# A change to a kernel

A Trainium2 kernel in Tile for eight cores. Each change is traced through the code before it is run; then its result is given, and at the end why.

## The inputs

From the reference program:

~~~python
D_MODEL = 2048
BATCH = 1
SEQ = 256
DEPTH = 1
GRID_W = 64
CTX_LEN = 256
N_MOD = 9
D_FF = 5504
A_HEADS = 8
A_HEAD_DIM = 128
A_DIM = A_HEADS * A_HEAD_DIM
A_CHUNK = 128
ROWS_PER_CHUNK = A_CHUNK // GRID_W
SSD_HEADS = 16
SSD_HEAD_DIM = 64
SSD_DIM = SSD_HEADS * SSD_HEAD_DIM
SSD_GROUPS = 2
SSD_HPG = SSD_HEADS // SSD_GROUPS
SSD_STATE = 128
SSD_CHUNK = 128
CONV_W = 5
XBC_DIM = SSD_DIM + 2 * SSD_GROUPS * SSD_STATE
MIX_DIM = A_DIM + SSD_DIM
IN_COLS = 2 * A_DIM + SSD_DIM + XBC_DIM + 2 * SSD_HEADS
EPS = 1e-6
kernel_name = 'hybrid_gmlp_ssd_macaron_prefix_block'
_first_inputs = setup_float32
_narrow_inputs = setup_float32
~~~

The reference program's inputs, by name, type and shape, before any split over the cores:

~~~text
x: bfloat16 [1, 256, 2048]
c: bfloat16 [1, 2048]
ctx: bfloat16 [1, 256, 2048]
c_ctx: bfloat16 [2048]
w_mod: bfloat16 [1, 2048, 18432]
b_mod: bfloat16 [1, 18432]
norm_ffn1: bfloat16 [1, 2048]
ffn1_w_gate: bfloat16 [1, 2048, 5504]
ffn1_w_up: bfloat16 [1, 2048, 5504]
ffn1_w_down: bfloat16 [1, 5504, 2048]
norm_mix: bfloat16 [1, 2048]
w_in: bfloat16 [1, 2048, 4640]
conv_w: bfloat16 [1, 5, 1536]
conv_b: bfloat16 [1, 1536]
dt_bias: bfloat16 [1, 2, 16]
a_log: bfloat16 [1, 2, 16]
d_skip: bfloat16 [1, 16]
ssd_norm_g: bfloat16 [1, 1024]
gmlp_norm_g: bfloat16 [1, 1024]
gmlp_norm_b: bfloat16 [1, 1024]
gmlp_w_s: bfloat16 [1, 8, 128, 128]
gmlp_b_s: bfloat16 [1, 8, 128]
w_out: bfloat16 [1, 2048, 2048]
norm_ffn2: bfloat16 [1, 2048]
ffn2_w_gate: bfloat16 [1, 2048, 5504]
ffn2_w_up: bfloat16 [1, 2048, 5504]
ffn2_w_down: bfloat16 [1, 5504, 2048]
norm_final: bfloat16 [2048]
~~~

## The kernel

This version passes the check below. Parts that the changes do not touch are left out, as marked.

~~~python
from contextlib import ExitStack
import concourse.bass as bass
import concourse.tile as tile
from concourse import mybir
BF = mybir.dt.bfloat16
U16 = mybir.dt.uint16
F32 = mybir.dt.float32
AF = mybir.ActivationFunctionType
OP = mybir.AluOpType
AX = mybir.AxisListType
ALL = ("core_a", "core_b", "hbm")
EPS = 1e-6
D = 2048
FF = 688
NSEM = 40
def input_shard_spec():
    return {
        "x": (None, None, ALL),
        "ctx": (None, None, ALL),
        "norm_ffn1": (None, ALL),
        "norm_mix": (None, ALL),
        "norm_ffn2": (None, ALL),
# ... lines 23 to 39 left out
def kernel(tc, ins, outs):
    nc = tc.nc
    with (
        tc.sbuf_pool(name="sb", bufs=1) as sb,
        tc.sbuf_pool(name="dn", bufs=1) as dn,
        tc.psum_pool(name="ps", bufs=1) as ps,
    ):
        with tc.manual_schedule(), ExitStack() as stack:
            _body(tc, nc, ins, outs[0], sb, ps, dn, stack)
def _body(tc, nc, ins, out, sb, ps, dn, stack):
    V, S, G, T, Y = nc.vector, nc.scalar, nc.gpsimd, nc.tensor, nc.sync
    def t(shape, dtype, name, **kw):
        return sb.tile(shape, dtype, name=name, **kw)
    doff = [0]
    def td(shape, dtype, name):
        n = 1
        for z in shape[1:]:
            n *= z
        n = (n * (2 if dtype == BF else 4) + 31) // 32 * 32
        o = doff[0]
        doff[0] += n
        assert doff[0] <= 24576, (name, doff[0])
        return dn.tile(shape, dtype, name=name, offset=o)
    def keep_warm(n, src):
        pw = ps.tile([128, 256], F32, name="warm", tag="tr", bufs=2)
        for _ in range(n):
            T.matmul(pw[:], idb[:], src, start=True, stop=True)
    def pmm(shape=(128, 512), dtype=F32, name="mm"):
        return ps.tile(list(shape), dtype, name=name, tag="mm", bufs=4)
    def psm(shape, dtype=F32, name="sm"):
        return ps.tile(list(shape), dtype, name=name, tag="sm", bufs=2)
    def ptr(shape, dtype=BF, name="tr"):
        return ps.tile(list(shape), dtype, name=name, tag="tr", bufs=2)
    SS0 = [t([128, 8, 2], F32, f"SS0{w}") for w in range(2)]
    H = [t([128, 8, 516], BF, f"H{j}") for j in range(2)]
    RS = [[t([128, 8, 256 + 4 * h], BF, f"RS{h}{j}") for j in range(2)] for h in range(2)]
    XG = [[H[j][:, :, 258:514] for j in range(2)], [H[j][:, :, 0:256] for j in range(2)]]
    SSQ = [t([128, 8, 2], F32, f"SSQ{h}") for h in range(2)]
    SH3 = t([128, 8, 4], BF, "SH3")
    SH6 = t([128, 8, 4], BF, "SH6")
    VST = t([128, 8, 4], F32, "VST")
    SSG = t([128, 8, 2], F32, "SSG")
    SSQ2 = t([128, 8, 2], F32, "SSQ2")
    shared = [*SS0, *H, *RS[0], *RS[1], *SSQ, SH3, SH6, VST, SSG, SSQ2]
    A2 = [H[0][:, :, 0:256], H[0][:, :, 258:514], H[1][:, :, 0:256], H[1][:, :, 258:514], RS[0][0][:], RS[0][1][:]]
    AO, SO = RS[0]
    X2G = [RS[1][0][:, :, 0:256], RS[1][1][:, :, 0:256]]
    FIN = RS[1]
    cc = stack.enter_context(tc.collective(replica_groups=[list(range(8))], shared_outs=[z[:] for z in shared], sems=NSEM))
    chain = []
    def dep(a, b):
        tc.add_manual_dep(a.ins, b.ins.name, mybir.DependencyInfo(mybir.DependencyClass.Sync, mybir.DependencyReason.DATA), reason="order")
    def ld(out_, in_, after=None, lag=3):
        i = Y.dma_start(out=out_, in_=in_)
        if len(chain) >= lag:
            dep(i, chain[-lag])
        if after is not None:
            dep(i, after)
        chain.append(i)
        return i
    def ld3(dst, src, n, after=None):
        step = 16 // n
        for k in range(0, 16, step):
            ld(dst[:, k : k + step], src[:, k : k + step], after)
    stA = t([128, 8, 256], BF, "stA", tag="snd", bufs=2)
    stB = t([128, 8, 256], BF, "stB", tag="snd", bufs=2)
    xtok = stA[:, 0:4, :]
    crow = t([32, 128], BF, "crow")
    prow = t([64, 128], BF, "prow")
    V.memset(prow[:], 0.0)
    wrm = t([128, 16], F32, "wrm")
    V.memset(wrm[:], 0.0)
    S.dma_start(out=xtok[:, 0:2, :], in_=ins["x"][0].rearrange("(b p) d -> p b d", p=128))
    pid = Y.partition_id()
    G.dma_start(out=crow[0:16, :], in_=ins["c"][0].rearrange("(k p) -> k p", p=128))
    G.dma_start(out=crow[16:32, :], in_=ins["c_ctx"].rearrange("(k p) -> k p", p=128))
    S.activation(wrm[:], wrm[:], AF.Silu)
    gate1 = t([128, 16, FF], BF, "gate1", tag="gate")
    up1 = t([128, 16, FF], BF, "up1", tag="up")
    gv1 = ins["ffn1_w_gate"][0].rearrange("(kb p) n -> p kb n", p=128)
    alg = t([128, 4], BF, "alg")
    pidg = G.partition_id()
    pidv = V.partition_id()
    bm = ins["b_mod"][0].rearrange("(k n) -> k n", k=9)
    wmv = ins["w_mod"][0].rearrange("(kb p) n -> p kb n", p=128)
    def load_wmod(k, after=None, halves=None):
        if halves is not None:
            for q in range(2):
                ld(halves[q], wmv[:, 8 * q : 8 * q + 8, bass.ds(pid * 256 + k * 2048, 256)], after)
            return halves
        wm = sb.tile([128, 16, 256], BF, name=f"wm{k}", tag="wm", bufs=2)
        ld3(wm, wmv[:, :, bass.ds(pid * 256 + k * 2048, 256)], 2, after)
        return wm
    wm = {}
    wm[1] = load_wmod(1)
    Y.dma_start(out=prow[18:20, :], in_=ins["norm_ffn1"][0].rearrange("(j p) -> j p", p=128))
    Y.dma_start(out=alg[:], in_=ins["a_log"][0].rearrange("a b -> (a b)").partition_broadcast(128))
    uv1 = ins["ffn1_w_up"][0].rearrange("(kb p) n -> p kb n", p=128)
    gv2 = ins["ffn2_w_gate"][0].rearrange("(kb p) n -> p kb n", p=128)
    uv2 = ins["ffn2_w_up"][0].rearrange("(kb p) n -> p kb n", p=128)
    def load_w(wt, src):
        for a, b in ((0, 344), (344, FF)):
            ld3(wt[:, :, a:b], src[:, :, a:b], 2)
    idf = t([128, 128], F32, "idf")
    onf = t([128, 128], F32, "onf")
    LE = t([128, 128], F32, "LE")
    GE = t([128, 128], F32, "GE")
    LT = t([128, 128], F32, "LT")
    GT = t([128, 128], F32, "GT")
# ... lines 149 to 159 left out
    def late_params():
# ... lines 161 to 164 left out
        G.dma_start(out=prw2[8:9, :], in_=ins["gmlp_norm_b"][:, :])
        grp = pidg // 4
        coff = [pidg * 128, grp * 128 + 1024, grp * 128 + 1280]
        for i in range(3):
            G.dma_start(out=prw2[10 + 6 * i : 15 + 6 * i, :], in_=ins["conv_w"][0][:, bass.ds(coff[i], 128)])
            G.dma_start(out=prw2[15 + 6 * i : 16 + 6 * i, :], in_=ins["conv_b"][:, bass.ds(coff[i], 128)])
        for h in range(2):
            G.dma_start(out=dsk[64 * h : 64 * h + 64, :], in_=ins["d_skip"][:, h : h + 1].partition_broadcast(64))
# ... lines 173 to 185 left out
    if True:
        nsem = [0]
        def bcast(dst, src, pattern="R p f -> S p R f", a2a=False):
            sem = cc.sems[nsem[0]]
            nsem[0] += 1
            kw = {"rearrange": pattern} if a2a else {"repeat": pattern}
            inc = cc.remote_dma_broadcast_einops(dst, src, remote_sem=sem, **kw)
            cc.wait_inc(sem, inc, acquire=[dst])
        def rstd_cols(dst, src_sum, n, scale):
            G.tensor_scalar(dst, src_sum, scale, EPS, op0=OP.mult, op1=OP.add)
            G.tensor_tensor(out=dst, in0=dst, in1=mhalf[:, 0:n], op=OP.pow)
        ssq0 = t([128, 4], F32, "ssq0")
        junk = t([128, 256], F32, "junk")
        def stream_stats(w):
            for i in range(2 * w, 2 * w + 2):
                q_ = S.activation(junk[:], xtok[:, i, :], AF.Square, accum_out=ssq0[:, i : i + 1])
            bcast(SS0[w][:], ssq0[:, 2 * w : 2 * w + 2])
            return q_
        def stream_cols(w):
            p_ = ptr([128, 2, 256])
            for j in range(2):
                for i in range(2):
                    T.transpose(p_[:, j, i * 128 : i * 128 + 128], xtok[:, 2 * w + i, j * 128 : j * 128 + 128], idb[:])
            V.tensor_copy(xT[:, :, 256 * w : 256 * w + 256], p_[:])
# ... lines 210 to 224 left out
        def early_columns():
            p_ = ptr([128, 64])
            T.transpose(p_[:], prow[:], idb[0:64, 0:64])
            V.tensor_copy(pcol[:, 0:20], p_[:, 0:20])
        bmc = pcol[:, 0:18].rearrange("p (j k) -> p k j", j=2)
        modc = t([128, 9, 2, 2], F32, "modc")
        def mod_done(k, pm):
            V.tensor_tensor(out=modc[:, k], in0=pm[:], in1=bmc[:, k, :].unsqueeze(2).to_broadcast([128, 2, 2]), op=OP.add)
# ... lines 233 to 246 left out
        def scale_cols(i, k):
            V.tensor_scalar(Ac[:, i], modc[:, k], 1.0, None, op0=OP.add)
            g = pcol[:, 18 + 2 * i : 20 + 2 * i]
            V.tensor_tensor(out=Ac[:, i], in0=Ac[:, i], in1=g.unsqueeze(2).to_broadcast([128, 2, 2]), op=OP.mult)
        rc0 = t([128, 4], F32, "rc0")
        def normalise(w):
            rs0 = t([128, 2], F32, "rs0", bufs=2)
            V.tensor_reduce(out=rs0[:], in_=SS0[w][:].rearrange("p r f -> p f r"), axis=AX.X, op=OP.add)
            rstd_cols(rc0[:, 2 * w : 2 * w + 2], rs0[:], 2, 1.0 / D)
            for i in range(2 * w, 2 * w + 2):
                V.tensor_scalar(xn[:, i, :], xtok[:, i, :], rc0[:, i : i + 1], None, op0=OP.mult)
            p_ = ptr([128, 2, 256])
            for j in range(2):
                for i in range(2):
                    T.transpose(p_[:, j, i * 128 : i * 128 + 128], xn[:, 2 * w + i, j * 128 : j * 128 + 128], idb[:])
            return p_
# ... lines 263 to 272 left out
        hs = [[stB[:, 4 + 2 * w + j, :] for j in range(2)] for w in range(2)]
        def modulate(w, src):
            for j in range(2):
                i = V.tensor_scalar(hs[w][j], src[j], Ac[:, 0, j, w : w + 1], modc[:, 0, j, w : w + 1], op0=OP.mult, op1=OP.add)
                bcast(XG[1 - w][j], hs[w][j])
            return i
# ... lines 279 to 288 left out
        def tail_pack(gt, ut, nm):
            tl = t([128, 16, 112], BF, nm, tag="tailw")
            G.memset(tl[:, :, 48:64], 0.0)
            G.tensor_copy(tl[:, :, 0:48], gt[:, :, 640:688])
            G.tensor_copy(tl[:, :, 64:112], ut[:, :, 640:688])
            return tl
# ... lines 295 to 298 left out
        def act1_of(f):
            return act1[:, f, :] if f < 5 else act1t[:]
        def kblocks():
            return [(j, R) for j in range(2) for R in range(8)]
        HS = [slice(256, 512), slice(0, 256)]
        HW = [1, 0]
        def glu1(h, f, gs, us, n):
            sg = t([128, 256], F32, "sg", tag="k2", bufs=2)
            S.activation(sg[0:n, :], gs, AF.Silu)
            V.tensor_tensor(out=act1_of(f)[0:n, HS[h]], in0=us, in1=sg[0:n, :], op=OP.mult)
        def gu1_pair(h):
            pq4 = [pmm([128, 256]) for _ in range(4)]
            for i, wt in enumerate((gate1, up1)):
                ko = [[(j, R) for R in range(8)] for j in range(2)] if i == 0 else [[(j, R) for R in range(4 * q, 4 * q + 4) for j in range(2)] for q in range(2)]
                for q in range(2):
                    for f in range(2):
                        for n, (j, R) in enumerate(ko[q]):
                            T.matmul(pq4[2 * f + i][:], wt[:, 2 * R + j, f * 128 : f * 128 + 128], XG[h][j][:, R, :], start=q == 0 and n == 0, stop=q == 1 and n == 7)
            for f in range(2):
                glu1(h, f, pq4[2 * f][:], pq4[2 * f + 1][:], 128)
        def gu1_f(h, f, mid=None):
            pg, pu = pmm([128, 256]), pmm([128, 256])
            for wt, pp in ((gate1, pg), (up1, pu)):
                if wt is up1 and mid is not None:
                    mid()
                for n, (j, R) in enumerate(kblocks()):
                    T.matmul(pp[:], wt[:, 2 * R + j, f * 128 : f * 128 + 128], XG[h][j][:, R, :], start=n == 0, stop=n == 15)
            glu1(h, f, pg[:], pu[:], 128)
        def gu1_trio(h, mid):
            pl = [[pmm([128, 256]) for _ in range(3)], None]
            for i, wt in enumerate((gate1, up1)):
                if i:
                    pl[1] = [psm([128, 256]), psm([128, 256]), pmm([128, 256])]
                for q in range(2):
                    for f in range(2, 5):
                        for n, (j, R) in enumerate((j, R) for R in range(4 * q, 4 * q + 4) for j in range(2)):
                            T.matmul(pl[i][f - 2][:], wt[:, 2 * R + j, f * 128 : f * 128 + 128], XG[h][j][:, R, :], start=q == 0 and n == 0, stop=q == 1 and n == 7)
                        if i and q:
# ... lines 337 to 339 left out
        def gu1_tail(h):
            pt = pmm([128, 256])
            for n, (j, R) in enumerate(kblocks()):
                T.matmul(pt[0:112, :], tail1[:, 2 * R + j, :], XG[h][j][:, R, :], start=n == 0, stop=n == 15)
            glu1(h, 5, pt[0:48, :], pt[64:112, :], 48)
# ... lines 345 to 351 left out
        def context_input():
            pcx = normalise(1)
            V.tensor_copy(xnT[:, :, 256:512], pcx[:])
            return modulate(1, [xnT[:, j, 256:512] for j in range(2)])
        mids = []
        gu1_trio(1, lambda: mids.append(context_input()))
# ... lines 358 to 369 left out
        wdt = t([128, 16, 32], BF, "wdt")
        wi = t([128, 5, 16, 128], BF, "wi")
        IXS, IB, IC, IZ, IU = range(5)
        o1, o2, o3 = 2048, 3072, 4608
        ld(wdt[:], wiv[:, :, o3 : o3 + 32])
        ld3(wv[:, :, 0:128], wiv[:, :, bass.ds(pid * 128 + 1024, 128)], 2)
        ld3(wi[:, IB], wiv[:, :, bass.ds(grpy * 128 + (o2 + 1024), 128)], 2)
        gate2 = t([128, 16, FF], BF, "gate2", tag="gate")
        up2 = t([128, 16, FF], BF, "up2", tag="up")
        def later_columns():
            p_ = ptr([128, 64])
            T.transpose(p_[:], prw2[:], idb[0:64, 0:64])
            V.tensor_copy(pcol[:, 20:46], p_[:, 2:28])
            for i in range(3):
                for tap in range(5):
                    G.tensor_scalar(cdg[:, i, tap, :], idf[:], pcol[:, 28 + 6 * i + tap : 29 + 6 * i + tap], None, op0=OP.mult)
            V.tensor_copy(dskf[:], dsk[:])
            V.tensor_scalar(ddg[:], idb[:], dskf[:], None, op0=OP.mult)
            p_ = ptr([128, 128])
            T.transpose(p_[:], wsr[:], idb[:])
            V.tensor_copy(wsT[:], p_[:])
        def spatial_bias():
            pw = psm([128, 128])
            T.matmul(pw[:], onb[:], wsT[:], start=True, stop=True)
            V.scalar_tensor_tensor(T2[:], pw[:], pcol[:, 26:27], bsr[:], op0=OP.mult, op1=OP.add)
        def half_bias():
            for i in range(3):
                V.tensor_scalar(hcb[:, i : i + 1], pcol[:, 33 + 6 * i : 34 + 6 * i], 0.5, None, op0=OP.mult)
        cdg = t([128, 3, 5, 128], BF, "cdg")
        dskf = t([128, 1], F32, "dskf")
        ddg = t([128, 128], BF, "ddg")
        wsT = t([128, 128], BF, "wsT")
        T2 = t([128, 128], F32, "T2")
        hcb = t([128, 3], F32, "hcb")
        G2 = t([128, 2, 2], F32, "G2")
        x1 = [[t([128, 256], F32, f"x1_{h}{j}") for j in range(2)] for h in range(2)]
        sq = [[t([128, 256], BF, f"sq_{h}{j}") for j in range(2)] for h in range(2)]
        def down1(h, j):
            snd = t([128, 8, 256], BF, "snd", bufs=2)
            for s2 in range(4):
                if j == 0 and s2 == 0:
                    pds = [pmm([128, 256]) for _ in range(2)]
                    last = 4 if h == 0 else 5
                    early = [f for f in range(6) if f != last]
                    for f, q in [(f, q) for q in range(2) for f in early] + [(last, 0), (last, 1)]:
                        T.matmul(pds[q][:], d1[:, f, 256 * q : 256 * q + 128], act1_of(f)[:, HS[h]], start=f == 0, stop=f == last)
                    V.tensor_copy(snd[:, 0, :], pds[0][:])
                    S.copy(snd[:, 1, :], pds[1][:])
                    continue
                pd = pmm([128, 2, 256])
                for q in range(2):
                    blk = 2 * (2 * s2 + q) + j
                    for f in range(6):
                        T.matmul(pd[:, q, :], d1[:, f, blk * 128 : blk * 128 + 128], act1_of(f)[:, HS[h]], start=f == 0, stop=f == 5)
                if s2 % 2 == 0:
                    V.tensor_copy(snd[:, 2 * s2 : 2 * s2 + 2, :], pd[:])
                else:
                    S.copy(snd[:, 2 * s2 : 2 * s2 + 2, :], pd[:])
            bcast(RS[h][j][:, :, 0:256], snd[:], "R p S f -> S p R f", a2a=True)
        def resid1(h, j):
            w = HW[h]
            pr = t([128, 256], F32, "rsum", tag="k1", bufs=4)
            V.tensor_reduce(out=pr[:], in_=RS[h][j][:, :, 0:256].rearrange("p r f -> p f r"), axis=AX.X, op=OP.add)
            V.scalar_tensor_tensor(x1[h][j][:], pr[:], G2[:, j, w : w + 1], xT[:, j, HS[h]], op0=OP.mult, op1=OP.add)
            xg = t([128, 256], BF, "xg", bufs=2)
            V.tensor_scalar(xg[:], x1[h][j][:], Ac[:, 1, j, w : w + 1], None, op0=OP.mult)
            bcast(XG[h][j], xg[:])
            S.activation(sq[h][j][:], x1[h][j][:], AF.Square)
        def resid1b(h):
            pq = psm([128, 2])
            for tb in range(2):
                for j in range(2):
                    T.matmul(pq[:, tb : tb + 1], sq[h][j][:, tb * 128 : tb * 128 + 128], onb[:, 0:1], start=j == 0, stop=j == 1)
            sqs = t([128, 2], F32, "sqs", bufs=2)
            i = V.tensor_copy(sqs[:], pq[:])
            bcast(SSQ[h][:], sqs[:])
            return i
        gu1_pair(0)
        down1(1, 0)
        down1(1, 1)
        mod_cols(2)
        wm[3] = load_wmod(3)
        mod_cols(4)
        ld3(wi[:, IC], wiv[:, :, bass.ds(grpy * 128 + (o2 + 1280), 128)], 2)
        ld3(wi[:, IXS], wiv[:, :, bass.ds(pid * 128 + o2, 128)], 2)
        wm[5] = load_wmod(5)
        ld3(wi[:, IU], wiv[:, :, bass.ds(pid * 128, 128)], 2)
        ld3(wi[:, IZ], wiv[:, :, bass.ds(pid * 128 + o1, 128)], 2)
        later_columns()
        half_bias()
# ... lines 460 to 465 left out
        for d_ in range(2):
            V.tensor_copy(wv[:, :, 128 + 2 * d_ : 130 + 2 * d_], wdt[:, :, bass.ds(pidv * 2 + 16 * d_, 2)])
        wm[7] = load_wmod(7, halves=[RS[1][q][:, :, 0:256] for q in range(2)])
        def shift3():
            mod_cols(3)
            s3 = t([128, 4], BF, "s3")
            V.tensor_copy(s3[:], modc[:, 3].rearrange("p j w -> p (j w)"))
            bcast(SH3[:], s3[:])
        gu1_f(0, 3, shift3)
        def row_diag(rc, n, nm):
            dg = t([128, n, 128], F32, "dg" + nm, tag="k2" if n > 2 else "k1", bufs=2 if n > 2 else 4)
            for i in range(n):
                V.tensor_scalar(dg[:, i, :], idf[:], rc[:, i : i + 1], None, op0=OP.mult)
            return dg
        def row_bcast(dg, n, outs_):
            pb_ = psm([128, n, 128])
            for i in range(n):
                T.matmul(pb_[:, i, :], onf[:], dg[:, i, :], start=True, stop=True)
            for o, sc in outs_:
                if sc is None:
                    S.copy(o, pb_[:].rearrange("p a b -> p (a b)"))
                else:
                    S.activation(o, pb_[:].rearrange("p a b -> p (a b)"), AF.Copy, scale=sc)
        def sum_cores(src, n, nm):
            o = t([128, n], F32, nm)
            V.tensor_reduce(out=o[:], in_=src.rearrange("p r f -> p f r"), axis=AX.X, op=OP.add)
            return o
        rcol = [None, None]
        rball = t([128, 512], F32, "rball")
        def mixstats(h):
            sm_ = sum_cores(SSQ[h][:], 2, f"ssum{h}")
            rcol[h] = t([128, 2], F32, f"rcol{h}")
            rstd_cols(rcol[h][:], sm_[:], 2, 1.0 / D)
        def mixrow(h, dg):
            row_bcast(dg, 2, [(rball[:, 256 * HW[h] : 256 * HW[h] + 256], None)])
        resid1b(1)
        gu1_tail(0)
        gu1_f(0, 4)
        mixstats(1)
        dgm1 = row_diag(rcol[1], 2, "m1")
        load_w(gate2, gv2)
        down1(0, 0)
        mixrow(1, dgm1)
        bwi = t([128, 5, 2], F32, "bwi")
        def shift_cols(i):
            pb = psm([128, 2])
            for n, (j, R) in enumerate(kblocks()):
                T.matmul(pb[:], wi[:, i, 2 * R + j, :], SH3[:, R, 2 * j : 2 * j + 2], start=n == 0, stop=n == 15)
            V.tensor_copy(bwi[:, i, :], pb[:])
        for j in range(2):
            V.tensor_copy(H[j][:, :, 256:258], SH3[:, :, 2 * j : 2 * j + 2])
        shift_cols(IB)
        bv = t([128, 132], F32, "bv")
        bdc = t([128, 4], F32, "bdc")
        pb = psm([128, 4])
        for n, (j, R) in enumerate(kblocks()):
            T.matmul(pb[:], SH3[:, R, 2 * j + 1 : 2 * j + 2].to_broadcast([128, 128]), wv[:, 2 * R + j, 128:132], start=n == 0, stop=n == 15)
        V.tensor_tensor(out=bdc[:], in0=pb[:], in1=dtb[:], op=OP.add)
        pb = psm([128, 132])
        for n, (j, R) in enumerate(kblocks()):
            T.matmul(pb[:], SH3[:, R, 2 * j : 2 * j + 1].to_broadcast([128, 128]), wv[:, 2 * R + j, :], start=n == 0, stop=n == 15)
        V.tensor_copy(bv[:], pb[:])
        V.tensor_tensor(out=bv[:, 128:132], in0=bv[:, 128:132], in1=dtb[:], op=OP.add)
        shift_cols(IXS)
        hbz = t([128, 1], F32, "hbz")
        down1(0, 1)
        resid1(0, 0)
        def proj(i):
            pp = ps.tile([128, 257], F32, name="pz", tag="tr", bufs=2) if i == IZ else pmm([128, 257])
            for n, (j, R) in enumerate(kblocks()):
                T.matmul(pp[:], wi[:, i, 2 * R + j, :], H[j][:, R, 0:257], start=n == 0, stop=n == 15)
            if i == IZ:
                V.tensor_scalar(hbz[:], pp[:, 256:257], 0.5, None, op0=OP.mult)
            else:
                V.tensor_copy(bwi[:, i, 0:1], pp[:, 256:257])
            return pp
        def proj2(i, mid=None):
            pp = pmm([128, 512])
            for n, (j, R) in enumerate(kblocks()):
                if n == 8 and mid is not None:
                    mid()
                T.matmul(pp[:].rearrange("p (w n) -> p w n", w=2), wi[:, i, 2 * R + j, :], H[j][:, R, :].rearrange("p (w n) -> p w n", w=2)[:, :, 0:256], start=n == 0, stop=n == 15)
            return pp
        def pad(pp, i):
            tmp = t([128, 256], F32, "ctmp", bufs=2)
            V.tensor_tensor(out=tmp[:], in0=pp[:, 0:256], in1=rball[:, 0:256], op=OP.mult)
            pt_ = t([128, 2, 260], BF, "cpad", bufs=2)
            G.memset(pt_[:, 0, 0:2], 0.0)
            G.memset(pt_[:, 0, 258:260], 0.0)
            V.tensor_scalar(pt_[:, 0, 2:258], tmp[:], bwi[:, i, 0:1], None, op0=OP.add)
            return pt_
        def pad2(pp, i):
            tmp = t([128, 512], F32, "ctmp2", tag="k2", bufs=2)
            V.tensor_tensor(out=tmp[:], in0=pp[:], in1=rball[:], op=OP.mult)
            pt_ = t([128, 2, 260], BF, "cpad", bufs=2)
            G.memset(pt_[:, :, 0:2], 0.0)
            G.memset(pt_[:, :, 258:260], 0.0)
            if i == IXS:
                S.activation(pt_[:, 0, 2:258], tmp[:, 0:256], AF.Identity, bias=bwi[:, i, 0:1])
            else:
                V.tensor_scalar(pt_[:, 0, 2:258], tmp[:, 0:256], bwi[:, i, 0:1], None, op0=OP.add)
            V.tensor_scalar(pt_[:, 1, 2:258], tmp[:, 256:512], bwi[:, i, 1:2], None, op0=OP.add)
            return pt_
        def silu_tanh(dst, src, hbias):
            th = t([128, 256], F32, "th", bufs=2)
            hf = t([128, 256], F32, "hf", tag="k1", bufs=4)
            S.activation(th[:], src, AF.Tanh, bias=hbias, scale=0.5)
            S.activation(hf[:], src, AF.Identity, bias=hbias, scale=0.5)
            V.scalar_tensor_tensor(dst, th[:], 1.0, hf[:], op0=OP.add, op1=OP.mult)
        def conv(pt_, i):
            pc = pmm([128, 256])
            for tap in range(5):
                T.matmul(pc[:], cdg[:, i, tap, :], pt_[:, 0, tap : tap + 256], start=tap == 0, stop=tap == 4)
            o = td([128, 256], BF, f"cv{i}")
            silu_tanh(o[:], pc[:], hcb[:, i : i + 1])
            return o
        def conv2(pt_, i):
            pc = pmm([128, 512])
            for tap in range(5):
                T.matmul(pc[:].rearrange("p (w n) -> p w n", w=2), cdg[:, i, tap, :], pt_[:, :, tap : tap + 256], start=tap == 0, stop=tap == 4)
            return pc
        def silu2(pc, i):
            o = td([128, 512], BF, f"cv{i}")
            for w in range(2):
                ws = slice(256 * w, 256 * w + 256)
                S.activation(o[:, ws], pc[:, ws], AF.Silu, bias=pcol[:, 33 + 6 * i : 34 + 6 * i])
            return o
        def tokmajor(src):
            p__ = ptr([128, 4, 128])
            for tb in range(4):
                T.transpose(p__[:, tb, :], src[:, tb * 128 : tb * 128 + 128], idb[:])
            return p__
        def softplus_a(raw, h):
            dts = t([128, 2, 4], F32, f"dts{h}")
            S.activation(dts[:], raw[:], AF.Softplus)
            a = t([128, 2, 4], F32, f"aa{h}")
            V.tensor_tensor(out=a[:], in0=dts[:], in1=negA[:].unsqueeze(1).to_broadcast([128, 2, 4]), op=OP.mult)
            return dts, a
        rawx = t([128, 2, 4], F32, "rawx")
        gvt = td([128, 2, 128], F32, "gvt")
        vst = t([128, 4], F32, "vst")
        pv = []
        for tb in range(2):
            pp = pmm([128, 132])
            for n, (j, R) in enumerate(kblocks()):
                T.matmul(pp[:], XG[1][j][:, R, tb * 128 : tb * 128 + 128], wv[:, 2 * R + j, :], start=n == 0, stop=n == 15)
            pv.append(t([128, 132], F32, "pv", bufs=2))
            V.scalar_tensor_tensor(pv[tb][:], pp[:], rcol[1][:, tb : tb + 1], bv[:], op0=OP.mult, op1=OP.add)
            V.tensor_copy(rawx[:, tb, :], pv[tb][:, 128:132])
        dtx, ax = softplus_a(rawx, 1)
        resid1(0, 1)
        pC = proj(IC)
        ptC = pad(pC, IC)
        E = [td([128, 4, 128], BF, f"E{c}") for c in range(2)]
        EA = [td([128, 4, 128], BF, f"EA{c}") for c in range(2)]
        pe = psm([128, 5, 4])
        T.matmul(pe[:, 0:2, 0:2], LE[:], ax[:, :, 0:2], start=True, stop=True)
        T.matmul(pe[:, 0:2, 2:4], GE[:], ax[:, :, 2:4], start=True, stop=True)
        T.matmul(pe[:, 2:4, :], onf[:], ax[:], start=True, stop=True)
        T.matmul(pe[:, 4, 0:2], GT[:], ax[:, 0, 0:2], start=True, stop=True)
        T.matmul(pe[:, 4, 2:4], LT[:], ax[:, 1, 2:4], start=True, stop=True)
        pacs = []
        for c in range(2):
            pac = pmm([128, 4, 128])
            pacs.append(pac)
            for i in range(4):
                T.matmul(pac[:, i, :], ax[:, c, i : i + 1].to_broadcast([128, 128]), (LE if i < 2 else GE)[:], start=True, stop=True)
        acol = t([128, 2, 4], F32, "acol")
        V.tensor_copy(acol[:], pe[:, 0:2, :])
        dwx = t([128, 3, 4], F32, "dwx")
        S.activation(dwx[:], pe[:, 2:5, :], AF.Exp)
        dx, wx = dwx[:, 0:2, :], dwx[:, 2, :]
        for c in range(2):
            sg_ = t([128, 4, 128], F32, "seg", tag="k2", bufs=2)
            for i in range(4):
                V.tensor_scalar(sg_[:, i, :], pacs[c][:, i, :], acol[:, c, i : i + 1], 0.0, op0=OP.subtract, op1=OP.min)
            S.activation(EA[c][:], pacs[c][:], AF.Exp)
            S.activation(E[c][:], sg_[:], AF.Exp)
        def mask_decays():
            for c in range(2):
                for i in range(4):
                    V.scalar_tensor_tensor(E[c][:, i, :], E[c][:, i, :], dtx[:, c, i : i + 1], (LE if i < 2 else GE)[:], op0=OP.mult, op1=OP.mult)
        for d_ in range(2):
            V.tensor_tensor(out=wx[:, 2 * d_ : 2 * d_ + 2], in0=wx[:, 2 * d_ : 2 * d_ + 2], in1=dtx[:, d_, 2 * d_ : 2 * d_ + 2], op=OP.mult)
        pu = proj(IU)
        sqc = resid1b(0)
        wo = t([128, 16, 256], BF, "wo", tag="wm", bufs=2)
        ld3(wo, ins["w_out"][0].rearrange("(kb p) n -> p kb n", p=128), 2, sqc)
        h6 = [t([128, 8, 256], BF, "h6", tag="snd", bufs=2) for _ in range(2)]
        wm[6] = load_wmod(6, halves=[z[:] for z in h6])
        load_w(up2, uv2)
        cx = conv(ptC, IC)
        mixstats(0)
        for tb in range(2):
            S.activation(gvt[:, tb, :], pv[tb][:, 0:128], AF.Gelu, accum_out=vst[:, 2 * tb : 2 * tb + 1])
            S.activation(junk[:, 0:128], gvt[:, tb, :], AF.Square, accum_out=vst[:, 2 * tb + 1 : 2 * tb + 2])
        bcast(VST[:], vst[:])
        pz = proj(IZ)
        ut = t([128, 256], F32, "ut", tag="k1", bufs=4)
        V.tensor_tensor(out=ut[:], in0=pu[:, 0:256], in1=rball[:, 0:256], op=OP.mult)
        gu = td([128, 256], F32, "gu")
        S.activation(gu[:], ut[:], AF.Gelu, bias=bwi[:, IU, 0:1])
        zt = t([128, 256], F32, "zt", tag="k1", bufs=4)
        V.tensor_tensor(out=zt[:], in0=pz[:, 0:256], in1=rball[:, 0:256], op=OP.mult)
        dgm0 = row_diag(rcol[0], 2, "m0")
        zs = td([128, 256], F32, "zs")
        raw = t([128, 2, 4], F32, "rawc")
        for tb in range(2):
            pp = psm([128, 4])
            for n, (j, R) in enumerate(kblocks()):
                T.matmul(pp[:], XG[0][j][:, R, tb * 128 : tb * 128 + 128], wv[:, 2 * R + j, 128:132], start=n == 0, stop=n == 15)
            V.scalar_tensor_tensor(raw[:, tb, :], pp[:], rcol[0][:, tb : tb + 1], bdc[:], op0=OP.mult, op1=OP.add)
        silu_tanh(zs[:], zt[:], hbz[:])
        zsg = td([128, 256], F32, "zsg")
        EC = [td([128, 4, 128], BF, f"EC{c}") for c in range(2)]
# ... lines 681 to 683 left out
        we = t([128, 2, 4], F32, "wec")
        pX = proj2(IXS, lambda: mixrow(0, dgm0))
        V.tensor_scalar(zsg[:], zs[:], pcol[:, 24:25], None, op0=OP.mult)
        vs = sum_cores(VST[:], 4, "vsum")
        mu = t([128, 2], F32, "mu")
        var = t([128, 2], F32, "var")
# ... lines 690 to 692 left out
        V.tensor_tensor(out=m2[:], in0=mu[:], in1=mu[:], op=OP.mult)
# ... lines 694 to 699 left out
        for tb in range(2):
            V.tensor_scalar(vn[:, tb, :], gvt[:, tb, :], mu[:, tb : tb + 1], rv[:, tb : tb + 1], op0=OP.subtract, op1=OP.mult)
        ptX = pad2(pX, IXS)
        we2 = [t([128, 2, 4], F32, f"we2{c}") for c in range(2)]
        def ctx_decays():
            pe = psm([128, 2, 4])
            for tb in range(2):
                T.matmul(pe[:, tb, 0:2], GT[:], ac[:, tb, 0:2], start=True, stop=tb == 1)
                if tb == 0:
                    T.matmul(pe[:, tb, 0:2], onf[:], ac[:, 1, 0:2], start=False, stop=True)
                T.matmul(pe[:, tb, 2:4], LT[:], ac[:, tb, 2:4], start=True, stop=tb == 0)
                if tb == 1:
                    T.matmul(pe[:, tb, 2:4], onf[:], ac[:, 0, 2:4], start=False, stop=True)
            S.activation(we[:], pe[:], AF.Exp)
            S.activation(wrm[:, 1:2], wrm[:, 0:1], AF.Silu)
        pB = proj2(IB, ctx_decays)
        pcX = conv2(ptX, IXS)
        cvX = silu2(pcX, IXS)
        ptB = pad2(pB, IB)
        pm_ = pmm([128, 256])
        for tb in range(2):
            T.matmul(pm_[:, tb * 128 : tb * 128 + 128], vn[:, tb, :], wsT[:], start=True, stop=True)
        pcB = conv2(ptB, IB)
        cvB = silu2(pcB, IB)
        V.tensor_tensor(out=we[:], in0=we[:], in1=dtc[:], op=OP.mult)
        for c in range(2):
            own, far = slice(2 * c, 2 * c + 2), slice(2 - 2 * c, 4 - 2 * c)
            V.tensor_copy(we2[c][:, :, own], we[:, :, own])
            V.tensor_tensor(out=we2[c][:, :, far], in0=we[:, :, far], in1=dx[:, 1 - c, far].unsqueeze(1).to_broadcast([128, 2, 2]), op=OP.mult)
        sT = t([128, 256], F32, "sT", tag="k1", bufs=4)
        for tb in range(2):
            V.scalar_tensor_tensor(sT[:, tb * 128 : tb * 128 + 128], pm_[:, tb * 128 : tb * 128 + 128], pcol[:, 25:26], T2[:], op0=OP.mult, op1=OP.add)
        ao = t([128, 256], BF, "ao")
        V.tensor_tensor(out=ao[:], in0=sT[:], in1=gu[:], op=OP.mult)
        bcast(AO[:], ao[:])
        pxt = tokmajor(cvX)
        xtk = td([128, 2, 128], BF, "xtk")
# ... lines 737 to 756 left out
        M = E
        pPs = []
        def b_products():
            pbt = tokmajor(cvB)
            S.copy(btk[:], pbt[:])
            for c in range(2):
                tk = slice(c * 128, c * 128 + 128)
                pPs.append(psm([128, 128]))
                T.matmul(pPs[c][:], cvB[:, tk], cx[:, tk], start=True, stop=True)
        pm7 = mod_cols(7, new=pmm, late=True, between=b_products)
        for c in range(2):
            pP = pPs[c]
            if c:
                pP = t([128, 128], F32, "pPs", tag="k1", bufs=4)
                S.copy(pP[:], pPs[c][:])
            (G if c else V).tensor_tensor(out=E[c][:], in0=E[c][:], in1=pP[:].unsqueeze(1).to_broadcast([128, 4, 128]), op=OP.mult)
        mod_done(7, pm7)
        scale_cols(2, 7)
        x1A = [td([128, 256], F32, f"x1A{j}") for j in range(2)]
        SP = [td([128, 4, 64], BF, f"SP{c}") for c in range(2)]
        for c in range(2):
            far = slice(2 - 2 * c, 4 - 2 * c)
            pS = pmm([128, 4, 64])
            for tb in range(2):
                T.matmul(pS[:].rearrange("p a b -> p (a b)"), btk[:, 2 + tb, :], xw[c][:, tb].rearrange("p a b -> p (a b)"), start=tb == 0, stop=tb == 1)
                if tb == 0:
                    T.matmul(pS[:, far, :].rearrange("p a b -> p (a b)"), btk[:, 1 - c, :], xwx[:, far, :].rearrange("p a b -> p (a b)"), start=False, stop=False)
            S.copy(SP[c][:], pS[:])
        yT = [pmm([128, 128], name=f"yT{c}") for c in range(2)]
        def y_skip(c):
            for hh in range(2):
                T.matmul(yT[c][64 * hh : 64 * hh + 64, :], ddg[:, 64 * hh : 64 * hh + 64], cvX[:, c * 128 : c * 128 + 128], start=True, stop=False)
        def y_local(c, last):
            for hh in range(2):
                for d_ in range(2):
                    T.matmul(yT[c][64 * hh : 64 * hh + 64, :], xtk[:, c, 64 * hh : 64 * hh + 64], M[c][:, 2 * d_ + hh, :], start=False, stop=last and d_ == 1)
        def y_state(c, last):
            for hh in range(2):
                for d_ in range(2):
                    T.matmul(yT[c][64 * hh : 64 * hh + 64, :], SP[c][:, 2 * d_ + hh, :], EC[c][:, 2 * d_ + hh, :], start=False, stop=last and d_ == 1)
        y_skip(0)
        y_skip(1)
        y_local(0, False)
        y_state(0, True)
        y_state(1, False)
        y_local(1, True)
        yo = t([128, 256], BF, "yo")
        for c in range(2):
            tk = slice(c * 128, c * 128 + 128)
            V.tensor_tensor(out=yo[:, tk], in0=yT[c][:], in1=zsg[:, tk], op=OP.mult)
        bcast(SO[:], yo[:])
        yz = td([128, 256], F32, "yz")
        for c in range(2):
            tk = slice(c * 128, c * 128 + 128)
            V.tensor_tensor(out=yz[:, tk], in0=yT[c][:], in1=zs[:, tk], op=OP.mult)
        ysq = t([128, 256], BF, "ysq")
        S.activation(ysq[:], yz[:], AF.Square)
        pa = [pmm([128, 256], name=f"pa{j}") for j in range(2)]
        def attn_out(j):
            for R in range(8):
                T.matmul(pa[j][:], wo[:, R, j * 128 : j * 128 + 128], AO[:, R, :], start=R == 0, stop=False)
        attn_out(0)
        def state_sums():
            pq = psm([128, 2])
            for tb in range(2):
                T.matmul(pq[:, tb : tb + 1], ysq[:, tb * 128 : tb * 128 + 128], onb[:, 0:1], start=True, stop=True)
            sqs = t([128, 2], F32, "sqs", bufs=2)
            V.tensor_copy(sqs[:], pq[:])
            bcast(SSG[:], sqs[:])
        for j in range(2):
            V.tensor_scalar(x1A[j][:], x1[1][j][:], Ac[:, 2, j, 0:1], None, op0=OP.mult)
        mod_cols(6, between=state_sums)
        s6 = t([128, 4], BF, "s6")
        V.tensor_copy(s6[:], modc[:, 6].rearrange("p j w -> p (j w)"))
        bcast(SH6[:], s6[:])
        h8 = [t([128, 8, 256], BF, "h8", tag="snd", bufs=2) for _ in range(2)]
        wm[8] = load_wmod(8, halves=[z[:] for z in h8])
        rg = t([128, 4], F32, "rg")
        for g in range(2):
            V.tensor_reduce(out=rg[:].rearrange("p (b g) -> p g b", g=2)[:, g, :], in_=SSG[:, 4 * g : 4 * g + 4, :].rearrange("p r f -> p f r"), axis=AX.X, op=OP.add)
        rgc = t([128, 4], F32, "rgc")
        rstd_cols(rgc[:], rg[:], 4, 1.0 / 512)
        x2 = [t([128, 256], F32, f"x2_{j}") for j in range(2)]
        sq2 = [t([128, 256], BF, f"sq2_{j}") for j in range(2)]
        x2t = t([128, 2, 256], F32, "x2t")
        u = [t([128, 256], BF, f"u{tb}", tag="k2", bufs=2) for tb in range(2)]
        attn_out(1)
        pp2 = [[pmm([128, 256]) for _ in range(2)], [psm([128, 256]) for _ in range(2)]]
        for tb in range(2):
            for g in range(2):
                for R in range(4):
                    T.matmul(pp2[tb][g][:], SO[:, 4 * g + R, tb * 128 : tb * 128 + 128], wo[:, 8 + 4 * g + R, :], start=R == 0, stop=R == 3)
        for j in range(2):
            V.tensor_copy(RS[1][j][:, :, 256:257], SH6[:, :, 2 * j : 2 * j + 1])
        for tb in range(2):
            e = t([128, 256], F32, "e0", tag="k1", bufs=4)
            for cs in (slice(0, 256),) if tb == 0 else (slice(0, 128), slice(128, 256)):
                S.activation(e[:, cs], pp2[tb][0][:, cs], AF.Copy, scale=rgc[:, 2 * tb : 2 * tb + 1])
                V.scalar_tensor_tensor(u[tb][:, cs], pp2[tb][1][:, cs], rgc[:, 2 * tb + 1 : 2 * tb + 2], e[:, cs], op0=OP.mult, op1=OP.add)
        mod_cols(5, new=pmm)
        m5A = t([128, 2], F32, "m5A")
        V.tensor_tensor(out=m5A[:], in0=modc[:, 5, :, 0], in1=Ac[:, 2, :, 0], op=OP.mult)
        for j in range(2):
# ... lines 860 to 862 left out
            xgi = V.scalar_tensor_tensor(xg[:], pa[j][:], m5A[:, j : j + 1], x1A[j][:], op0=OP.mult, op1=OP.add)
            bcast(X2G[j], xg[:])
        for j in range(2):
            V.scalar_tensor_tensor(x2[j][:], pa[j][:], modc[:, 5, j, 0:1], x1[1][j][:], op0=OP.mult, op1=OP.add)
            S.activation(sq2[j][:], x2[j][:], AF.Square)
        keep_warm(6, xT[:, 0, 0:256])
        mod_cols(8)
        m8c = t([128, 2], F32, "m8c")
        V.tensor_scalar(m8c[:], modc[:, 8, :, 0], 0.5, None, op0=OP.mult)
        for j in range(2):
            p__ = ps.tile([128, 2, 128], F32, name="trf", tag="tr", bufs=2)
# ... lines 874 to 877 left out
        for tb in range(2):
            for j in range(2):
                T.matmul(pq[:, tb : tb + 1], sq2[j][:, tb * 128 : tb * 128 + 128], onb[:, 0:1], start=j == 0, stop=j == 1)
        sqs = t([128, 2], F32, "sqs", bufs=2)
        sq2c = V.tensor_copy(sqs[:], pq[:])
        bcast(SSQ2[:], sqs[:])
        tail2 = tail_pack(gate2, up2, "tail2")
        S.activation(wrm[:, 1:2], wrm[:, 0:1], AF.Silu)
        doff[0] = 0
        d2 = td([128, 6, 8, 256], BF, "d2")
        dv2 = ins["ffn2_w_down"][0]
        for R in range(8):
# ... lines 890 to 893 left out
        def glu2(f, gq, uq, n_):
            V.tensor_copy(bgu[0:n_, f, 0:1], gq[:, 256:257])
            V.tensor_copy(bgu[0:n_, f, 1:2], uq[:, 256:257])
            gs, us = gq[:, 0:256], uq[:, 0:256]
            tg = t([128, 256], F32, "tg", tag="k1", bufs=4)
            tu = t([128, 256], F32, "tu", tag="k1", bufs=4)
            V.tensor_tensor(out=tg[0:n_, :], in0=gs, in1=rb2[0:n_, :], op=OP.mult)
            S.activation(tg[0:n_, :], tg[0:n_, :], AF.Silu, bias=bgu[0:n_, f, 0:1])
            V.tensor_tensor(out=tu[0:n_, :], in0=us, in1=rb2[0:n_, :], op=OP.mult)
            a_ = act2[0:n_, f, :] if f < 5 else act2t[0:n_, :]
            V.scalar_tensor_tensor(a_, tu[0:n_, :], bgu[0:n_, f, 1:2], tg[0:n_, :], op0=OP.add, op1=OP.mult)
            bcast(A2[f] if f < 5 else A2[f][0:48, :, 0:256], a_)
        pq4 = [pmm([128, 257]) for _ in range(4)]
        for j in range(2):
            for f in range(2):
                for i, wt in enumerate((gate2, up2)):
                    for R in range(8):
                        T.matmul(pq4[2 * f + i][:], wt[:, 2 * R + j, f * 128 : f * 128 + 128], RS[1][j][:, R, 0:257], start=j == 0 and R == 0, stop=j == 1 and R == 7)
            if j == 0:
                sm_ = sum_cores(SSQ2[:], 2, "ssum2")
                rc2 = t([128, 2], F32, "rc2")
                rstd_cols(rc2[:], sm_[:], 2, 1.0 / D)
# ... lines 916 to 923 left out
        for n, (j, R) in enumerate(kblocks()):
# ... lines 925 to 942 left out
        def fin_stats(tb):
            ss = t([128, 1], F32, "ssf", bufs=2)
            V.tensor_reduce(out=ss[:], in_=FIN[tb][:, :, 256 : 258 + 2 * tb].bitcast(F32), axis=AX.XY, op=OP.add)
            S.activation(ss[:], ss[:], AF.Sqrt, scale=1.0 / D, bias=epsc[:])
            V.reciprocal(rfin[:, tb : tb + 1], ss[:])
        def fin_out(tb, a, b, eng):
            if eng is V:
                V.tensor_scalar(ots[tb][:, a:b, :], FIN[tb][:, a:b, 0:256], rfin[:, tb : tb + 1], None, op0=OP.mult)
            else:
                S.activation(ots[tb][:, a:b, :], FIN[tb][:, a:b, 0:256], AF.Copy, scale=rfin[:, tb : tb + 1])
            q_ = S if eng is S and tb else Y
            q_.dma_start(out=out[0, tb * 128 : tb * 128 + 128, a * 256 : b * 256], in_=ots[tb][:, a:b, :].rearrange("p r f -> p (r f)"))
# ... lines 955 to 975 left out
~~~

## The check

Each version is built for the chip and then run in the instruction-level simulator with its race detector on. The run must end, and the outputs must be finite and agree with the reference within bounds. A version can fail by a data race, a semaphore race, a deadlock, NaN or inf, wrong values, a read of memory that it has not written, or a refusal by the build. The simulator fills memory that was never written with NaN and refuses most reads of bytes that still belong to an earlier tile. Tile gives a tile its slot at its first write; tiles of one tag take their slots in the order in which the code first writes them, while other ready work may be reordered; a deadlock over slots is found when the kernel is built.

## Change 1, to the kernel above

~~~diff
--- before.py
+++ after.py
@@ -77,12 +77,14 @@
     SSQ = [t([128, 8, 2], F32, f"SSQ{h}") for h in range(2)]
     SH3 = t([128, 8, 4], BF, "SH3")
     SH6 = t([128, 8, 4], BF, "SH6")
+    CG = t([128, 8, 64], BF, "CG")
     VST = t([128, 8, 4], F32, "VST")
     SSG = t([128, 8, 2], F32, "SSG")
     SSQ2 = t([128, 8, 2], F32, "SSQ2")
-    shared = [*SS0, *H, *RS[0], *RS[1], *SSQ, SH3, SH6, VST, SSG, SSQ2]
+    shared = [*SS0, *H, *RS[0], *RS[1], *SSQ, SH3, SH6, CG, VST, SSG, SSQ2]
     A2 = [H[0][:, :, 0:256], H[0][:, :, 258:514], H[1][:, :, 0:256], H[1][:, :, 258:514], RS[0][0][:], RS[0][1][:]]
     AO, SO = RS[0]
+    BG = RS[0][1][:, :, 0:128]
     X2G = [RS[1][0][:, :, 0:256], RS[1][1][:, :, 0:256]]
     FIN = RS[1]
     cc = stack.enter_context(tc.collective(replica_groups=[list(range(8))], shared_outs=[z[:] for z in shared], sems=NSEM))
@@ -120,6 +122,8 @@
     alg = t([128, 4], BF, "alg")
     pidg = G.partition_id()
     pidv = V.partition_id()
+    pidt = T.partition_id()
+    quart = pidt % 4
     bm = ins["b_mod"][0].rearrange("(k n) -> k n", k=9)
     wmv = ins["w_mod"][0].rearrange("(kb p) n -> p kb n", p=128)
     def load_wmod(k, after=None, halves=None):
@@ -403,7 +407,7 @@
         hcb = t([128, 3], F32, "hcb")
         G2 = t([128, 2, 2], F32, "G2")
         x1 = [[t([128, 256], F32, f"x1_{h}{j}") for j in range(2)] for h in range(2)]
-        sq = [[t([128, 256], BF, f"sq_{h}{j}") for j in range(2)] for h in range(2)]
+        sq = [[None, None], [None, None]]
         def down1(h, j):
             snd = t([128, 8, 256], BF, "snd", bufs=2)
             for s2 in range(4):
@@ -434,6 +438,7 @@
             xg = t([128, 256], BF, "xg", bufs=2)
             V.tensor_scalar(xg[:], x1[h][j][:], Ac[:, 1, j, w : w + 1], None, op0=OP.mult)
             bcast(XG[h][j], xg[:])
+            sq[h][j] = t([128, 256], BF, f"sq_{h}{j}", tag=f"sq{j}")
             S.activation(sq[h][j][:], x1[h][j][:], AF.Square)
         def resid1b(h):
             pq = psm([128, 2])
@@ -515,6 +520,7 @@
         for j in range(2):
             V.tensor_copy(H[j][:, :, 256:258], SH3[:, :, 2 * j : 2 * j + 2])
         shift_cols(IB)
+        shift_cols(IC)
         bv = t([128, 132], F32, "bv")
         bdc = t([128, 4], F32, "bdc")
         pb = psm([128, 4])
@@ -546,9 +552,18 @@
                     mid()
                 T.matmul(pp[:].rearrange("p (w n) -> p w n", w=2), wi[:, i, 2 * R + j, :], H[j][:, R, :].rearrange("p (w n) -> p w n", w=2)[:, :, 0:256], start=n == 0, stop=n == 15)
             return pp
-        def pad(pp, i):
+        def group_slice(i, n, off, dst):
+            pp = ps.tile([128, n], F32, name="grp", tag="tr", bufs=2)
+            for m, (j, R) in enumerate(kblocks()):
+                T.matmul(pp[:], wi[:, i, 2 * R + j, :], H[j][:, R, bass.ds(off, n)], start=m == 0, stop=m == 15)
+            o = t([128, n], BF, f"grp{i}")
+            S.copy(o[:], pp[:])
+            bcast(dst, o[:])
+        def grouped(src):
+            return src[:, bass.ds((pidv // 4) * 4, 4), :]
+        def pad(src, i):
             tmp = t([128, 256], F32, "ctmp", bufs=2)
-            V.tensor_tensor(out=tmp[:], in0=pp[:, 0:256], in1=rball[:, 0:256], op=OP.mult)
+            V.tensor_tensor(out=tmp[:].rearrange("p (q n) -> p q n", q=4), in0=grouped(src), in1=rball[:, 0:256].rearrange("p (q n) -> p q n", q=4), op=OP.mult)
             pt_ = t([128, 2, 260], BF, "cpad", bufs=2)
             G.memset(pt_[:, 0, 0:2], 0.0)
             G.memset(pt_[:, 0, 258:260], 0.0)
@@ -556,7 +571,10 @@
             return pt_
         def pad2(pp, i):
             tmp = t([128, 512], F32, "ctmp2", tag="k2", bufs=2)
-            V.tensor_tensor(out=tmp[:], in0=pp[:], in1=rball[:], op=OP.mult)
+            if i == IB:
+                V.tensor_tensor(out=tmp[:].rearrange("p (q n) -> p q n", q=4), in0=grouped(pp), in1=rball[:].rearrange("p (q n) -> p q n", q=4), op=OP.mult)
+            else:
+                V.tensor_tensor(out=tmp[:], in0=pp[:], in1=rball[:], op=OP.mult)
             pt_ = t([128, 2, 260], BF, "cpad", bufs=2)
             G.memset(pt_[:, :, 0:2], 0.0)
             G.memset(pt_[:, :, 258:260], 0.0)
@@ -613,9 +631,8 @@
             V.scalar_tensor_tensor(pv[tb][:], pp[:], rcol[1][:, tb : tb + 1], bv[:], op0=OP.mult, op1=OP.add)
             V.tensor_copy(rawx[:, tb, :], pv[tb][:, 128:132])
         dtx, ax = softplus_a(rawx, 1)
+        group_slice(IC, 64, quart * 64, CG[:])
         resid1(0, 1)
-        pC = proj(IC)
-        ptC = pad(pC, IC)
         E = [td([128, 4, 128], BF, f"E{c}") for c in range(2)]
         EA = [td([128, 4, 128], BF, f"EA{c}") for c in range(2)]
         pe = psm([128, 5, 4])
@@ -648,6 +665,8 @@
         for d_ in range(2):
             V.tensor_tensor(out=wx[:, 2 * d_ : 2 * d_ + 2], in0=wx[:, 2 * d_ : 2 * d_ + 2], in1=dtx[:, d_, 2 * d_ : 2 * d_ + 2], op=OP.mult)
         pu = proj(IU)
+        group_slice(IB, 128, quart * 128 + (quart // 2) * 2, BG)
+        ptC = pad(CG[:], IC)
         sqc = resid1b(0)
         wo = t([128, 16, 256], BF, "wo", tag="wm", bufs=2)
         ld3(wo, ins["w_out"][0].rearrange("(kb p) n -> p kb n", p=128), 2, sqc)
@@ -712,10 +731,10 @@
                     T.matmul(pe[:, tb, 2:4], onf[:], ac[:, 0, 2:4], start=False, stop=True)
             S.activation(we[:], pe[:], AF.Exp)
             S.activation(wrm[:, 1:2], wrm[:, 0:1], AF.Silu)
-        pB = proj2(IB, ctx_decays)
+        ctx_decays()
         pcX = conv2(ptX, IXS)
         cvX = silu2(pcX, IXS)
-        ptB = pad2(pB, IB)
+        ptB = pad2(BG, IB)
         pm_ = pmm([128, 256])
         for tb in range(2):
             T.matmul(pm_[:, tb * 128 : tb * 128 + 128], vn[:, tb, :], wsT[:], start=True, stop=True)
@@ -801,6 +820,7 @@
         y_state(1, False)
         y_local(1, True)
         yo = t([128, 256], BF, "yo")
+        V.tensor_copy(wrm[:, 8:16], AO[:, :, 0])
         for c in range(2):
             tk = slice(c * 128, c * 128 + 128)
             V.tensor_tensor(out=yo[:, tk], in0=yT[c][:], in1=zsg[:, tk], op=OP.mult)
@@ -837,7 +857,7 @@
         rgc = t([128, 4], F32, "rgc")
         rstd_cols(rgc[:], rg[:], 4, 1.0 / 512)
         x2 = [t([128, 256], F32, f"x2_{j}") for j in range(2)]
-        sq2 = [t([128, 256], BF, f"sq2_{j}") for j in range(2)]
+        sq2 = [t([128, 256], BF, f"sq2_{j}", tag=f"sq{j}") for j in range(2)]
         x2t = t([128, 2, 256], F32, "x2t")
         u = [t([128, 256], BF, f"u{tb}", tag="k2", bufs=2) for tb in range(2)]
         attn_out(1)
~~~

### Trace

1. Hunks in order.
 - `CG` [128,8,64] bf16 joins `shared`; `BG` names columns 0:128 of `RS[0][1]`, the buffer that is also `SO` and `A2[5]`.
 - `pidt`, `quart`: a register value on the tensor engine.
 - `sq` becomes late tiles under tags `sq0`, `sq1`, one slot each; `sq2_j` joins those tags.
 - `shift_cols(IC)` added, one more `psm` tile.
 - `group_slice` (PSUM tag `tr`, tile `grp{i}`, one broadcast each), `grouped`; `pad` and `pad2` take gathered data.
 - `proj(IC)` goes; `group_slice(IC, ...)` precedes `resid1(0, 1)`; `group_slice(IB, ...)` and `pad(CG[:], IC)` follow `proj(IU)`.
 - `proj2(IB, ctx_decays)` goes; `ctx_decays()` is called directly; `pad2(BG, IB)`.
 - A vector copy of `AO[:, :, 0]` into `wrm[:, 8:16]` before `yo` is filled.

2. Do the slices cover the right tokens? For IB the offset is `quart * 128 + (quart // 2) * 2`: quart 0 reads H columns 0..127, quart 1 reads 128..255, quart 2 reads 258..385, quart 3 reads 386..513. The two SH3 columns 256:258 are skipped, and 514 is within 516. For IC the offsets 0, 64, 128, 192 with 64 columns end at 256, which is all of `XG[1]`. `rball` holds h=1 at 0:256 and h=0 at 256:512 (`HW = [1, 0]`), so the token order agrees.

3. Do the four gathered senders share one weight slice? `grouped` takes ranks `(pidv // 4) * 4` onward: core 5 takes 4..7, core 0 takes 0..3, and the end is at most 8. The IB and IC weights load at `grpy * 128`; grpy's definition is left out, but the conv weights use `grp = pidg // 4`. In `pad`, [128,4,64] meets rball's 256 split q=4; in `pad2`, [128,4,128] meets 512 split q=4. Both inputs are SBUF and begin at partition 0, so the quadrant hazard does not arise.

4. Who now writes `bwi[:, IC, 0:1]`? Formerly `proj` copied column 256. `shift_cols(IC)` now writes both columns from SH3 with the same weights, before `pad`. Its weight load was issued before the IXS load that `shift_cols(IXS)` already needs. IB's columns came from `shift_cols(IB)` before and still do.

5. Can a remote BG write land while another core still reads `RS[0][1]`? The reader is `V.tensor_reduce(... RS[h][j][:, :, 0:256] ...)` in `resid1(0, 1)`. That core's `xg` follows the reduce through `x1`, and is broadcast to `XG[0][1] = H[1][:, :, 258:514]`. A sender with quart 2 or 3 truly reads those columns in `group_slice(IB)`, so its matmuls must wait for all eight `xg`. Quart 0 and 1 read only 0..255. But one program runs on all cores, and the read is `H[j][:, R, bass.ds(off, n)]` with a register offset: the instruction that must wait for quart 2 is the same instruction for quart 0. The wait therefore exists on every core, and BG leaves only after every core's reduce.

6. Can SO (the `yo` broadcast) overwrite BG before another core's `pad2(BG, IB)` has read it? The removed `proj2(IB)` gave no such guard, since BG is new. The added `V.tensor_copy(wrm[:, 8:16], AO[:, :, 0])` reads all eight sender slots, so it waits for every core's `ao`. On each core `ao` is a vector instruction written after the vector read of BG in `pad2`. The Trainium skill's page on PSUM states that the VectorE queue is strict FIFO; beyond queue order, the broadcast waits on the completed `ao`, whose predecessors `sT` and the earlier read lie in the same stream. `yo` is written by vector instructions after the copy, so SO leaves only after all BG reads. The chain is closed.

7. Is AO's own landing in `RS[0][0]` still ordered after every core's `resid1(0, 0)`? `proj2(IXS)` still reads all of `XG[0]`; its result goes through `pad2(pX, IXS)` on the vector engine before `ao`. Removing `proj2(IB)` takes away a second copy of this wait only.

8. Does `group_slice(IC)` before `resid1(0, 1)` meet the arriving `XG[0][1]`? Its real reads end at column 255, while arrivals start at 258, so the bytes are disjoint. If the register slice also counts as reading `XG[0][0]`, that broadcast was sent in `resid1(0, 0)` beforehand; no later work is needed for it, hence no cycle across cores.

9. CG: written only by the broadcast, read only by `pad` after its acquire. `pad` stands after `proj(IU)`; each core's CG is sent earlier, from a scalar copy that needs only the matmuls. The vector engine's wait does not hold up anything that CG needs: `softplus_a` and the decays come before it.

10. Slots. `sq_1j` is read by `resid1b(1)`, issued before `resid1(0, 0)`, so `sq_0j` can take the slot. `sq_0j` is read by `resid1b(0)`, well before `sq2_j` is written. No square tile is required while its successor is due. `resid1(1, j)` calls are left out, but `resid1b(1)` needs their results first.

11. PSUM. `tr` has two slots: grp IC, grp IB, then `pz`; each grp is emptied by `S.copy`, which depends on no later tile. At 512 bytes or less each fits a bank. `mm` loses `pC` and `pB`, so the live set only falls; `pu` is read by `ut` before four further `mm` tiles are needed. `ctx_decays` keeps its `psm` order after `mixrow`'s tile; its input `ac` is set in left-out lines ahead of `pX`.

12. Space: `CG` 1024 bytes plus grp tiles 128 and 256 is 1408 added; six square tiles of 512 become two, saving 2048. The sum falls.

13. Semaphores: the printed broadcasts count SS0 2, modulate 4, down1 4, resid1 4, SSQ 2, SH3, VST, AO, SO, SSG, SH6 six, X2G 2, SSQ2 1, A2 6, giving 31. Two more make 33, leaving 7 of `NSEM = 40` for the left-out final exchange. Each index is used once, so increments do not mix.

14. Legality: group matmuls read SBUF and write fp32 PSUM; the copy out is on the scalar engine, which may read PSUM. BF16 offsets are element aligned. The `wrm[:, 8:16]` target was memset and is otherwise unused; shape [128,8] matches. `grp` in bf16 adds one rounding to B and C, which `cpad` rounds to bf16 anyway, so the loss is small.

15. No fault has been established. The riskiest new access is the reuse of `RS[0][1]` as BG and then SO; the `AO[:, :, 0]` copy closes its release and the register-offset read of H closes its entry. Residual doubt lies in the unseen final broadcasts and in how the build treats the register slice. The forecast is a pass.

Verdict before the run: it passes the check (chance of passing: 80 in 100).

### Result

The version passed the check.

## Why change 1 passed

A near version failed with a data race:

~~~text
concourse.bass_interp.WorkerRaceCondition: Worker process crashed during simulation: 1 (exit code 1), 2 (exit code 1), 3 (exit code 1), 4 (exit code 1), 6 (exit code 1), 7 (exit code 1), 8 (exit code 1)
Worker 1 raised bass_rust.RaceCondition: Multi-core race on RS01_110: prior op issued by core 0, current op issued by core 3 (detected on core 0)
WRITE(RS01_110) without proper synchronization with prior op READ(RS01_110) which is core 0 DVE instruction #139, but this WRITE is only synchronized with core 0 DVE instructions through #111.
[cut]
~~~

From that version to this one:

~~~diff
--- before.py
+++ after.py
@@ -821,4 +821,5 @@
         y_local(1, True)
         yo = t([128, 256], BF, "yo")
+        V.tensor_copy(wrm[:, 8:16], AO[:, :, 0])
         for c in range(2):
             tk = slice(c * 128, c * 128 + 128)
~~~

The weakest place is `RS[0][1]`, which now holds `BG` and then `SO`. `pad2(BG, IB)` reads all of the group's `BG` slots on the vector engine; later each core pushes `yo` into every core's `SO`. A fast core could therefore overwrite a slow core's `BG`. The line that prevents this is `V.tensor_copy(wrm[:, 8:16], AO[:, :, 0])`.

`cc.wait_inc` holds no engine here; this core's later reads and writes of the acquired buffer wait. The copy is such a read, so it waits for `ao` from all eight cores. Each core writes `ao` on its vector engine after its `BG` read, and the Trainium skill's PSUM page calls that queue strict FIFO. The same order puts the copy before the writes of `yo`, so `SO` leaves only afterwards.

The near version lacks only this line. There, the next printed read of `AO` is in `attn_out`, after `bcast(SO[:], yo[:])`. Its message reports core 3 writing `RS01_110`, which is synchronized with core 0's DVE only through #111, against a read at #139. The message does not quote the lines: the pair is likely the `SO` push and the `grouped` read of `BG`. The deciding rule comes from the code and the wait semantics; the message confirms the gap.

On a chip. No chip run of this version is shown, and a pass in the simulator leaves that open.

The trace in hindsight. The forecast was right, and step 6 decided it: the `AO` copy, the vector queue and `yo` form the chain that the near run shows to be necessary.

Step 14 is false in "was memset and is otherwise unused": the opening `S.activation(wrm[:], wrm[:], AF.Silu)` reads and writes columns 8:16 too. No later printed line reads them.

The recounts hold: 1408 bytes added against 2048 saved, and 31 plus 2 broadcasts.

Step 5 rested on how the builder treats a register slice, step 3 on the left-out definition of `grpy`, step 10 on left-out `resid1(1, j)` calls, and step 13 on a left-out final exchange. The pass settles these for the simulator only.

To carry over. When a change reuses a receive buffer for a second broadcast, check that the sender, before it sends, waits for something from every core that is sent after that core's last read of the first contents. An acquire declared on another buffer does not by itself hold back the second broadcast; here it did so only through the copy that touches that buffer.
